# A change to a kernel

A Trainium2 kernel in Tile. Each change is traced through the code before it is run; then its result is given, and at the end why.

## The inputs

From the reference program:

~~~python
D_MODEL = 2048
BATCH = 1
SEQ = 1024
DEPTH = 1
D_MIX = D_MODEL
POOL_WIDTH = D_MIX // 2
SSM_WIDTH = D_MIX - POOL_WIDTH
POOL_WINDOWS = (2, 4, 8, 16)
N_POOL_GROUPS = len(POOL_WINDOWS)
POOL_GROUP = POOL_WIDTH // N_POOL_GROUPS
SSM_GROUP = 16
N_SSM_GROUPS = SSM_WIDTH // SSM_GROUP
SSM_STATE = 64
PLE_DIM = 256
EPS = 1e-6
DT_MIN = 1e-3
DT_MAX = 1e-1
A_RE_MAX = -1e-4
kernel_name = "hybrid_pool_s5_parallel_heads"
_drawn_inputs = setup_inputs
def setup_inputs(seed: int = 0) -> dict:
    key = jax.random.key(seed)
    ks = jax.random.split(key, 20)
    f32 = jnp.float32
    n = lambda k, shape, s: jax.random.normal(k, shape, f32) * s
    x = jax.random.normal(ks[0], (BATCH, SEQ, D_MODEL), f32)
    p = jax.random.normal(ks[1], (DEPTH, BATCH, SEQ, PLE_DIM), f32)
    norm_gain = 1.0 + n(ks[2], (DEPTH, D_MODEL), 0.02)
    w_in = n(ks[3], (DEPTH, D_MODEL, 2 * D_MIX), D_MODEL ** -0.5)
    w_pool = n(ks[4], (DEPTH, N_POOL_GROUPS, POOL_GROUP, POOL_GROUP), POOL_GROUP ** -0.5)
    pool_scale = 1.0 + n(ks[5], (DEPTH, POOL_WIDTH), 0.02)
    a_re = -0.5 + n(ks[6], (DEPTH, N_SSM_GROUPS, SSM_STATE), 0.01)
    a_im = (math.pi * jnp.arange(SSM_STATE, dtype=f32))[None, None, :] + n(
        ks[7], (DEPTH, N_SSM_GROUPS, SSM_STATE), 0.01)
    log_dt = jax.random.uniform(ks[8], (DEPTH, N_SSM_GROUPS), f32,
                                math.log(DT_MIN), math.log(DT_MAX))
    b_scale = (2.0 * SSM_GROUP) ** -0.5
    b_re = n(ks[9], (DEPTH, N_SSM_GROUPS, SSM_STATE, SSM_GROUP), b_scale)
    b_im = n(ks[10], (DEPTH, N_SSM_GROUPS, SSM_STATE, SSM_GROUP), b_scale)
    c_scale = SSM_STATE ** -0.5
    c_re = n(ks[11], (DEPTH, N_SSM_GROUPS, SSM_GROUP, SSM_STATE), c_scale)
    c_im = n(ks[12], (DEPTH, N_SSM_GROUPS, SSM_GROUP, SSM_STATE), c_scale)
    d_skip = n(ks[13], (DEPTH, SSM_WIDTH), 1.0)
    w_glu = n(ks[14], (DEPTH, SSM_WIDTH, 2 * SSM_WIDTH), SSM_WIDTH ** -0.5)
    w_out = n(ks[15], (DEPTH, D_MIX, D_MODEL), D_MIX ** -0.5)
    w_ple = n(ks[16], (DEPTH, PLE_DIM, D_MODEL), PLE_DIM ** -0.5)
    w_ple_gate = n(ks[17], (DEPTH, D_MODEL, D_MODEL), D_MODEL ** -0.5)
    final_gain = 1.0 + n(ks[18], (D_MODEL,), 0.02)
    return {"x": x, "p": p, "norm_gain": norm_gain, "w_in": w_in, "w_pool": w_pool,
            "pool_scale": pool_scale, "a_re": a_re, "a_im": a_im, "log_dt": log_dt,
            "b_re": b_re, "b_im": b_im, "c_re": c_re, "c_im": c_im, "d_skip": d_skip,
            "w_glu": w_glu, "w_out": w_out, "w_ple": w_ple, "w_ple_gate": w_ple_gate,
            "final_gain": final_gain}
def setup_inputs(seed=0):
    import zlib
    import numpy as np
    out = dict(_drawn_inputs(seed))
    spreads = {}
    factors = {'norm_gain': 5.666,
     'pool_scale': 22.026,
     'a_re': 64.0,
     'a_im': 41.92,
     'log_dt': 42.184,
     'b_re': 58.896,
     'b_im': 58.88,
     'c_re': 59.28,
     'c_im': 58.264,
     'final_gain': 8.054,
     'p': 7.946,
     'w_ple': 7.938,
     'w_ple_gate': 8.0}
    for name, (base, spread) in spreads.items():
        noise = np.random.default_rng([zlib.crc32(name.encode()), seed]).standard_normal(out[name].shape)
        drawn = base * np.exp(spread * noise) if base else spread * noise
        out[name] = __import__('jax').numpy.asarray(drawn.astype(out[name].dtype))
    for name, factor in factors.items():
        out[name] = (out[name] * factor).astype(out[name].dtype)
    return out
~~~

## The kernel

This version passes the check below. Parts that the changes do not touch are left out, as marked.

~~~python
from contextlib import ExitStack
import concourse.bass as bass
import concourse.tile as tile
from concourse import mybir
from concourse._compat import with_exitstack
from concourse.masks import make_identity
F32 = mybir.dt.float32
F32R = mybir.dt.float32r
I32 = mybir.dt.int32
AF = mybir.ActivationFunctionType
ALU = mybir.AluOpType
PSUM = bass.MemoryType.PSUM
DRAM = bass.MemoryType.DRAM
P = 128
L = 1024
HT = 512
D = 2048
KD = D // P
W = 1024
KW = W // P
G = 64
N = 64
C = 16
T = 8
NC = L // T
EPS = 1e-6
A_RE_MAX = -1e-4
MAGIC = 12582912.0
NW = 6
@with_exitstack
def hybrid_trunk(ctx: ExitStack, tc: tile.TileContext, x, p, norm_gain, w_in, w_pool, pool_scale,
                 a_re, a_im, log_dt, b_re, b_im, c_re, c_im, d_skip, w_glu, w_out, w_ple,
                 w_ple_gate, final_gain, out):
    nc = tc.nc
    sp = nc.sync
    dve = nc.vector
    act = nc.scalar
    pool = nc.gpsimd
    pe = nc.tensor
    x = x[0]
    p = p[0, 0]
    out = out[0]
    w_in = w_in[0].rearrange("(k p) c -> p k c", p=P)
    w_pool = w_pool[0]
# ... lines 45 to 48 left out
    cst = ctx.enter_context(tc.tile_pool(name="cst", bufs=1))
    s_p = ctx.enter_context(tc.tile_pool(name="s_p", bufs=32))
    q_p = ctx.enter_context(tc.tile_pool(name="q_p", bufs=2))
    r_p = ctx.enter_context(tc.tile_pool(name="r_p", bufs=3))
    w_p = ctx.enter_context(tc.tile_pool(name="w_p", bufs=NW))
    st_p = ctx.enter_context(tc.tile_pool(name="st_p", bufs=11))
    mm_p = ctx.enter_context(tc.tile_pool(name="mm_p", bufs=4, space=PSUM))
    aux_p = ctx.enter_context(tc.tile_pool(name="aux_p", bufs=4, space=PSUM))
    dr = ctx.enter_context(tc.tile_pool(name="dr", bufs=1, space=DRAM))
    ctx.enter_context(tc.manual_schedule())
    xT_d = dr.tile([D, L], F32, name="xT_d")
    u_d = dr.tile([W, T, NC], F32, name="u_d")
    g_d = dr.tile([W, T, NC], F32, name="g_d")
    sg_d = dr.tile([W, L], F32, name="sg_d")
    pg_d = dr.tile([W, L], F32, name="pg_d")
    ya_d = dr.tile([W, L], F32, name="ya_d")
    h_d = dr.tile([D, L], F32, name="h_d")
    B_d = dr.tile([P, G, P], F32, name="B_d")
    L_d = dr.tile([P, G, P], F32, name="L_d")
    K_d = dr.tile([G * C * P + P], F32, name="K_d")
    def st(dt=F32, shape=(P, HT), name="st"):
        return st_p.tile(list(shape), dt, tag="st", name=name)
    def slot(name):
        return s_p.tile([P, 2, HT], F32R, tag="S", name=name)
    def aux(name="aux"):
        return aux_p.tile([P, HT], F32, tag="aux", name=name)
    def f(ap):
        return ap.bitcast(F32)
    def tt(eng, o, a, b, op):
        eng.tensor_tensor(out=o, in0=a, in1=b, op=op)
    def ts(eng, o, a, s1, op0, s2=None, op1=None):
        if op1 is None:
            eng.tensor_scalar(out=o, in0=a, scalar1=s1, scalar2=None, op0=op0)
        else:
            eng.tensor_scalar(out=o, in0=a, scalar1=s1, scalar2=s2, op0=op0, op1=op1)
    def stt(o, a, s, b, op0, op1):
        dve.scalar_tensor_tensor(out=o, in0=a, scalar=s, in1=b, op0=op0, op1=op1)
    par = st(name="par")[0:40, 0:P]
    sp.dma_start(out=par[0:16], in_=norm_gain[0].rearrange("(k p) -> k p", p=P))
    sp.dma_start(out=par[16:32], in_=final_gain.rearrange("(k p) -> k p", p=P))
    sp.dma_start(out=par[32:40], in_=pool_scale[0].rearrange("(k p) -> k p", p=P))
    ident = cst.tile([P, P], F32, name="ident")
    make_identity(nc, ident)
    ones = cst.tile([P, P], F32, name="ones")
    dve.memset(ones, 1.0)
    inv = cst.tile([P, 16], F32, name="inv")
    for i in range(16):
        pool.memset(inv[:, i:i + 1], 1.0 / (i + 1))
    sgn = cst.tile([P, 2], F32, name="sgn")
    pool.memset(sgn[0:64, 0:1], -1.0)
    pool.memset(sgn[64:128, 0:1], 1.0)
    pool.memset(sgn[0:64, 1:2], 1.0)
    pool.memset(sgn[64:128, 1:2], -1.0)
    mhalf = cst.tile([P, 4], F32, name="mhalf")
    pool.memset(mhalf, -0.5)
    AR = cst.tile([P, 64], F32, name="AR")
    AI = cst.tile([P, 64], F32, name="AI")
    AR2 = cst.tile([P, 64], F32, name="AR2")
    AI2 = cst.tile([P, 64], F32, name="AI2")
    tA = cst.tile([P, 64], F32, name="tA")
    tB = cst.tile([P, 64], F32, name="tB")
    dT = cst.tile([16, G], F32, name="dT")
    parT = cst.tile([P, 40], F32, name="parT")
    mask = cst.tile([P, T], F32, name="mask")
    mk = st(name="mk")[0:T, 0:P]
    pool.memset(mk, 0.0)
    for i in range(T):
        pool.memset(mk.rearrange("p (c i) -> p c i", i=T)[0:T - i, :, i], 1.0)
    rstd = cst.tile([P, L], F32, tag="rs", name="rstd")
    ssq = cst.tile([P, 2, 4, 8], F32, name="ssq")
    rs4 = cst.tile([P, 2, 4], F32, name="rs4")
    chunks = []
    steps = []
    def chunk(ap, nk):
        chunks.append({"ap": ap, "nk": nk, "raw": None, "last": None})
        return len(chunks) - 1
    def step(ch, kk, mats, pre=(), post=()):
        chunks[ch]["last"] = len(steps)
        steps.append({"ch": ch, "kk": kk, "mats": mats, "pre": list(pre), "post": list(post),
                      "w": None, "nw": 1, "dur": 1.28 * len(mats)})
    def wide_step(ch, mats, post=()):
        if ch is not None:
            chunks[ch]["last"] = len(steps)
        steps.append({"ch": ch, "kk": None, "mats": mats, "pre": [], "post": list(post),
                      "w": None, "nw": 0 if ch is None else 2, "dur": 0.64 * len(mats)})
    acts = {}
    banks = {}
    bg = []
    clock = [0.0, 0.0]
    late = []
    def store(o, i, n=1):
        late.append([n, o, i])
    def emit_stores(every=False):
        for e in list(late):
            e[0] -= 1
            if e[0] < 0 or every:
                late.remove(e)
                sp.dma_start(out=e[1], in_=e[2])
    def load(c):
        ch = chunks[c]
        ch["raw"] = r_p.tile([P, 4, P], F32, tag="raw", name="raw")
        o = ch["raw"][:, 0:ch["nk"]]
        if len(ch["ap"].shape) == 2:
            o = o.rearrange("p a c -> p (a c)")
        sp.dma_start(out=o, in_=ch["ap"])
    def split(s):
        sd = steps[s]
        if sd["ch"] is None:
            return
        if sd["kk"] is None:
            raw = chunks[sd["ch"]]["raw"].rearrange("p a c -> p (a c)")
            sd["w"] = split_wide(raw)
            return
        raw = chunks[sd["ch"]]["raw"][:, sd["kk"]:sd["kk"] + 2]
        w = w_p.tile([P, 2, 2, P], F32R, tag="w", name="w")
        act.copy(out=w[:, 0], in_=raw)
        tt(dve, w[:, 1], raw, f(w[:, 0]), ALU.subtract)
        sd["w"] = w
    def split_wide(raw):
        hi, lo = (w_p.tile([P, 2, 2, P], F32R, tag="w", name="w").rearrange(
            "p a b c -> p (a b c)") for _ in range(2))
        act.copy(out=hi, in_=raw)
        tt(dve, lo, raw, f(hi), ALU.subtract)
        return hi, lo
    def run_mats(s):
        sd = steps[s]
        w = sd["w"]
        if sd["kk"] is None:
            for key, new, ak, cols, wk, start, stop in sd["mats"]:
                if start:
                    banks[key] = new()
                hi, lo = w or acts[wk]
                a = acts[ak]
                for j, (ai, b) in enumerate(((0, hi), (0, lo), (1, hi))):
                    pe.matmul(out=banks[key], lhsT=a[:, ai, cols], rhs=b, start=start and j == 0,
                              stop=stop and j == 2)
            return
        for key, ks, start, stop in sd["mats"]:
            if start:
                banks[key] = mm_p.tile([P, HT], F32, tag="mm", name="mm")
        for i in range(2):
            for j, (wi, ai) in enumerate(((0, 0), (0, 1), (1, 0))):
                for key, ks, start, stop in sd["mats"]:
                    a = acts[ks[i]]
                    pe.matmul(out=banks[key], lhsT=w[:, wi, i], rhs=a[:, ai],
                              start=start and i == 0 and j == 0, stop=stop and i == 1 and j == 2)
    SA = 4
    state = {"split": 0, "load": 0}
    def emit_loads():
        while state["load"] < len(chunks):
            c = state["load"]
            if c >= 3 and chunks[c - 3]["last"] >= state["split"]:
                return
            load(c)
            state["load"] += 1
    def emit(s):
        emit_loads()
        emit_stores()
        while (state["split"] <= min(s + SA, len(steps) - 1)
               and sum(d["nw"] for d in steps[s:state["split"] + 1]) <= NW):
            split(state["split"])
            state["split"] += 1
        sd = steps[s]
        for fn in sd["pre"]:
            fn()
        while clock[1] <= clock[0]:
            for g in list(bg):
                if next(g, "end") == "end":
                    bg.remove(g)
            clock[1] += 2.56
        run_mats(s)
        clock[0] += sd["dur"]
        for fn in sd["post"]:
            fn()
        sd["w"] = None
    def block(wap, ks, halves, akey, bkey, post):
        n = len(ks)
        for c0 in range(0, n, 4):
            nk = min(4, n - c0)
            ch = chunk(wap[:, c0:c0 + nk], nk)
            for kk in range(0, nk, 2):
                k = c0 + kk
                mats = [((bkey, h), [(akey(ks[k + i]), h) for i in range(2)], k == 0, k + 2 == n)
                        for h in halves]
                last = k + 2 == n
                step(ch, kk, mats, post=[(lambda h=h: post(h)) for h in halves] if last else ())
    xq = {}
    def x_load(h, j):
        if h and j < 6:
            xq[h, j] = s_p.tile([P, 4, 256], F32, tag="S", name="xs")
        else:
            if j % 4 == 0 or (h and j == 6):
                xq["t"] = q_p.tile([P, 4, 4, 256], F32, tag="Q", name="xq")
            xq[h, j] = xq["t"][:, j % 4]
        sp.dma_start(out=xq[h, j],
                     in_=x[h * HT:(h + 1) * HT, j * 256:(j + 1) * 256].rearrange(
                         "(t q) c -> q t c", q=P))
    def x_proc(h, j):
        xr = xq.pop((h, j))
        for d in range(2):
            k = 2 * j + d
            b = aux()
            for i in range(4):
                pe.transpose(b[:, i * P:(i + 1) * P], xr[:, i, d * P:(d + 1) * P], ident)
            xt = st(name="xt")
            act.copy(out=xt, in_=b)
            sl = slot("hn")
            acts[("hn", k), h] = sl
            ts(dve, sl[:, 0], xt, parT[:, k:k + 1], ALU.mult)
            stt(sl[:, 1], xt, parT[:, k:k + 1], f(sl[:, 0]), ALU.mult, ALU.subtract)
            store(xT_d[k * P:(k + 1) * P, h * HT:(h + 1) * HT], xt, 2)
        junk = st(name="junk")
        for i in range(4):
            act.activation(out=junk[:, 0:256], in_=xr[:, i], func=AF.Square,
                           accum_out=ssq[:, h, i, j:j + 1])
    def x_rstd_a(h):
        dve.tensor_reduce(out=rs4[:, h], in_=ssq[:, h], axis=mybir.AxisListType.X, op=ALU.add)
        ts(dve, rs4[:, h], rs4[:, h], 1.0 / D, ALU.mult, EPS, ALU.add)
        tt(pool, rs4[:, h], rs4[:, h], mhalf, ALU.pow)
    def x_rstd_d(h):
        dg = st(name="dg")
        for i in range(4):
            ts(dve, dg[:, i * P:(i + 1) * P], ident, rs4[:, h, i:i + 1], ALU.mult)
        xq["dg", h] = dg
    def x_rstd_b(h):
        b = aux()
        dg = xq.pop(("dg", h))
        for i in range(4):
            pe.matmul(out=b[:, i * P:(i + 1) * P], lhsT=ones, rhs=dg[:, i * P:(i + 1) * P],
                      start=True, stop=True)
        act.copy(out=rstd[:, h * HT:(h + 1) * HT], in_=b)
    def rs(h):
        return rstd[:, h * HT:(h + 1) * HT]
    def u_post(mb):
        def post(h):
            o = st(name="u")
            b = banks.pop((("u", mb), h))
            tt(dve, o.rearrange("p (t k) -> p k t", t=T), b.rearrange("p (k t) -> p k t", t=T),
               rs(h).rearrange("p (k t) -> p k t", t=T), ALU.mult)
            store(u_d[mb * P:(mb + 1) * P, :, h * 64:(h + 1) * 64],
                  o.rearrange("p (t k) -> p t k", t=T))
        return post
    def gate_post(nm, mb, dst):
        def post(h):
            a = st(name="ga")
            b = banks.pop(((nm, mb), h))
            tt(dve, a, b, rs(h), ALU.mult)
            s = st(name="gs")
            act.activation(out=s, in_=a, func=AF.Sigmoid)
            tt(pool if nm == "sg" else dve, s, s, a, ALU.mult)
            store(dst[mb * P:(mb + 1) * P, h * HT:(h + 1) * HT], s, 2)
        return post
    def hn_key(k):
        return ("hn", k)
    ALLK = list(range(KD))
    def in_cols(col):
        return w_in[:, :, col * P:(col + 1) * P]
    NH = 3
    for h in range(2):
        for c0 in range(0, KD, 4):
            chs = [chunk(in_cols(16 + mb)[:, c0:c0 + 4], 4) for mb in range(NH)]
            order = [(kk, mb) for kk in (0, 2) for mb in range(NH)]
            if c0 in (4, 8):
                order.sort(key=lambda a: a[1])
            for kk, mb in order:
                k = c0 + kk
                step(chs[mb], kk, [((("u", mb), h), [(("hn", k), h), (("hn", k + 1), h)],
                                    k == 0, k + 2 == KD)],
                     post=[lambda mb=mb, h=h: u_post(mb)(h)] if k + 2 == KD else ())
    for j in range(8):
        at = max(0, 3 * j - 4)
        steps[at]["pre"].append(lambda j=j: x_proc(0, j))
    for j in range(8):
        at = 3 * j + 3
        steps[at]["pre"].insert(0, lambda j=j: x_load(1, j))
        steps[at + 13]["pre"].append(lambda j=j: x_proc(1, j))
    steps[18]["pre"].append(lambda: x_rstd_a(0))
    steps[20]["pre"].append(lambda: x_rstd_d(0))
    steps[21]["pre"].append(lambda: x_rstd_b(0))
    steps[39]["pre"].append(lambda: x_rstd_a(1))
    steps[41]["pre"].append(lambda: x_rstd_d(1))
    steps[42]["pre"].append(lambda: x_rstd_b(1))
    for mb in range(NH, KW):
        block(in_cols(16 + mb), ALLK, (0, 1), hn_key, ("u", mb), u_post(mb))
    pr = {}
    def wait(n):
        for _ in range(n):
            yield
    def both(*gens):
        gens = list(gens)
        while gens:
            gens = [g for g in gens if next(g, "end") != "end"]
            yield
    def ss_prep():
        qa = q_p.tile([P, 4096], F32, tag="Q", name="qa")
        qb = q_p.tile([P, 4096], F32, tag="Q", name="qb")
        PR = qa[:, 0:576].rearrange("p (i g) -> p i g", i=9)
        PI = qa[:, 576:1152].rearrange("p (i g) -> p i g", i=9)
# ... lines 347 to 355 left out
        for j in range(2):
            sp.dma_start(out=nav[:, 0, j], in_=a_re[0])
            sp.dma_start(out=nav[:, 1, j], in_=a_im[0])
        sp.dma_start(out=na[0:64, 256:272], in_=d_skip[0].rearrange("(g c) -> g c", c=C))
        sp.dma_start(out=tmp[:, 0], in_=log_dt[0].partition_broadcast(P))
        nb = qb[0:64, 0:2048].rearrange("g (q c) -> g q c", c=C)
        for r, src in enumerate((b_re, b_im)):
            sp.dma_start(out=qb[0:64, r * 1024:(r + 1) * 1024],
                         in_=src[0].rearrange("g n c -> g (n c)"))
        yield
# ... lines 366 to 368 left out
        for r in range(2):
            pe.transpose(b[:, r * 64:(r + 1) * 64], na[0:64, r * 128:(r + 1) * 128],
                         ident[0:64, 0:64])
        pe.transpose(b[0:16, 128:192], na[0:64, 256:272], ident[0:64, 0:64])
        LR, LI, DT, MG, AN, K_, R_, E_, S_, CO, QR, QI, X1, X2 = (tmp[:, i] for i in range(1, 15))
        dve.tensor_copy(out=dT, in_=b[0:16, 128:192])
        ts(dve, LR, b[:, 0:64], A_RE_MAX, ALU.min)
        dve.tensor_copy(out=LI, in_=b[:, 64:128])
        for j in range(2):
            b = aux()
            for c in range(8):
                pe.transpose(b[:, c * 64:(c + 1) * 64], nb[:, :, 8 * j + c], ident[0:64, 0:64])
            bv = b.rearrange("p (c g) -> p g c", c=8)
            sl = slice(8 * j, 8 * j + 8)
            act.copy(out=pr["L1"][:, :, sl], in_=bv)
            dve.tensor_copy(out=pr["L2"][0:64, :, sl], in_=bv[64:128])
            dve.tensor_copy(out=pr["L2"][64:128, :, sl], in_=bv[0:64])
            yield
        def exp(o, a):
            ts(pool, R_, a, -87.0, ALU.max, 88.0, ALU.min)
            ts(pool, K_, R_, 1.4426950408889634, ALU.mult, MAGIC, ALU.add)
            ts(pool, K_, K_, MAGIC, ALU.subtract)
            for v in (-0.693359375, 2.12194440e-4):
                ts(pool, E_, K_, v, ALU.mult)
                tt(pool, R_, R_, E_, ALU.add)
            c = [1.0, 1.0, 1 / 2, 1 / 6, 1 / 24, 1 / 120, 1 / 720, 1 / 5040]
            ts(pool, E_, R_, c[7], ALU.mult)
            for i in range(6, 0, -1):
                ts(pool, E_, E_, c[i], ALU.add)
                tt(pool, E_, E_, R_, ALU.mult)
            ts(pool, K_, K_, 127.0, ALU.add, 8388608.0, ALU.mult)
            pool.tensor_copy(out=S_.bitcast(I32), in_=K_)
            ts(pool, E_, E_, 1.0, ALU.add)
            tt(pool, o, E_, S_, ALU.mult)
        tt(pool, X1, LR, LR, ALU.mult)
        tt(pool, X2, LI, LI, ALU.mult)
        tt(pool, X1, X1, X2, ALU.add)
        exp(DT, tmp[:, 0])
        yield from wait(4)
        dve.reciprocal(out=X1, in_=X1)
        tt(pool, X2, LR, DT, ALU.mult)
        exp(MG, X2)
        yield from wait(4)
        tt(pool, AN, LI, DT, ALU.mult)
        ts(pool, K_, AN, 0.15915494309189535, ALU.mult, MAGIC, ALU.add)
        ts(pool, K_, K_, MAGIC, ALU.subtract)
        for v in (-6.28125, -0.0019350051879882812, -3.019915981956753e-07):
# ... lines 416 to 461 left out
        def bc(v):
            return v.unsqueeze(2).to_broadcast([P, G, C])
# ... lines 464 to 472 left out
    def bc4(v, g0):
        return v[:, g0:g0 + 4].unsqueeze(2).to_broadcast([P, 4, T, C])
    def pw(v, g0, i0):
        return v[:, i0:i0 + T, g0:g0 + 4].rearrange("p i g -> p g i").unsqueeze(3).to_broadcast(
            [P, 4, T, C])
# ... lines 478 to 503 left out
        sp.dma_start(out=K_d[G * C * P:].unsqueeze(0), in_=z[0:1, 0:P])
# ... lines 505 to 563 left out
    V = {}
    def u_rows(dst, g0):
        sp.dma_start(out=dst.rearrange("p (g k) -> p g k", g=4),
                     in_=u_d.rearrange("(g c) t k -> (c t) g k", c=C)[:, g0:g0 + 4])
    def ss_v():
        for i in range(2):
            V[i] = q_p.tile([P, 64, 64], F32, tag="Q", name="V")
        tiles = {}
        def ld(g0):
            if g0 < G:
                bt = st(name="vb")
                ut = st(name="vu")
                sp.dma_start(out=bt.rearrange("p (g m) -> p g m", g=4), in_=B_d[:, g0:g0 + 4])
                u_rows(ut, g0)
                tiles[g0] = bt, ut
        ld(0)
        yield
        ld(4)
        yield
        for g0 in range(0, G, 4):
            ld(g0 + 8)
            bt, ut = tiles.pop(g0)
            b = aux()
            for i in range(4):
                pe.matmul(out=b[:, i * P:(i + 1) * P], lhsT=bt[:, i * P:(i + 1) * P],
                          rhs=ut[:, i * P:(i + 1) * P], start=True, stop=True)
            n = 0
            bv = b.rearrange("p (c e k) -> p c e k", c=2, e=2)
            for e in range(2):
                for r in range(2):
                    for hf in range(2):
                        o = V[hf][e * 64:e * 64 + 64, :, r * 32 + g0 // 2:r * 32 + g0 // 2 + 2]
                        i = bv[r * 64:r * 64 + 64, :, e, hf * 64:hf * 64 + 64]
                        if n % 2:
                            dve.tensor_copy(out=o.rearrange("p k c -> p c k"), in_=i)
                        else:
                            act.copy(out=o.rearrange("p k c -> p c k"), in_=i)
                        n += 1
            yield
    def cmul(eng, cur, prev, ar, ai, t1, t2):
        tt(eng, t1, prev, ar, ALU.mult)
        n = len(prev.shape)
        a, b = ("p (r c) -> p r c", 1) if n == 2 else ("p k (r c) -> p k r c", 2)
        sw = prev.rearrange(a, r=2)
        sw = sw[:, ::-1] if n == 2 else sw[:, :, ::-1]
        tt(eng, t2.rearrange(a, r=2), sw, ai.rearrange(a, r=2), ALU.mult)
        tt(eng, cur, cur, t1, ALU.add)
        tt(eng, cur, cur, t2, ALU.add)
    def bulk(eng, cur, prev):
        n = cur.shape[1]
        t1 = st(name="t1")[:, 0:n * 64].rearrange("p (k c) -> p k c", c=64)
        t2 = st(name="t2")[:, 0:n * 64].rearrange("p (k c) -> p k c", c=64)
        cmul(eng, cur, prev, AR.unsqueeze(1).to_broadcast([P, n, 64]),
             AI.unsqueeze(1).to_broadcast([P, n, 64]), t1, t2)
    def ss_scan():
        for j in range(8):
            v = V[j // 4][:, (j % 4) * 16:(j % 4) * 16 + 16]
            bulk(pool if j % 2 else dve, v[:, 1::2], v[:, 0::2])
            yield
        yield
        for k in range(3, NC, 2):
            prev = V[(k - 2) // 64][:, (k - 2) % 64]
            cur = V[k // 64][:, k % 64]
            cmul(dve, cur, prev, AR2, AI2, tA, tB)
            if k % 16 == 15:
                a = k - 15
                v = V[a // 64]
                a %= 64
                if a:
                    bulk(pool, v[:, a:a + 16:2], v[:, a - 1:a + 14:2])
                else:
                    bulk(pool, v[:, 2:16:2], v[:, 1:14:2])
                    if k > 64:
                        bulk(pool, v[:, 0:1], V[0][:, 63:64])
            if k % 4 == 3:
                yield
        yield
    def ss_y():
        tiles = {}
        def ld(g0):
            if g0 >= G:
                return
            lt, ttl, ut, sv = (st(name=nm) for nm in ("yl", "yt", "yu", "ys"))
            sp.dma_start(out=lt.rearrange("p (g m) -> p g m", g=4), in_=L_d[:, g0:g0 + 4])
            kr = K_d[g0 * C * P:]
            sp.dma_start(out=ttl.rearrange("p (g m) -> p g m", g=4),
                         in_=bass.AP(tensor=kr.tensor, offset=kr.offset,
                                     ap=[[C, P], [C * P, 4], [1, P]]))
            u_rows(ut, g0)
            tiles[g0] = lt, ttl, ut, sv
        def mask_t(g0):
            lt, tr, ut, sv = tiles[g0]
            tm = st(name="ytm")
            tt(pool, tm.rearrange("p (g c i) -> p g i c", g=4, i=T),
               tr.rearrange("p (g i c) -> p g i c", g=4, i=T),
               mask.unsqueeze(1).unsqueeze(3).to_broadcast([P, 4, T, C]), ALU.mult)
            tiles[g0] = lt, tm, ut, sv
        def shift(g0):
# ... lines 662 to 666 left out
            for e in range(2):
                dve.memset(sv[:, e, :, 0:1], 0.0)
                for r in range(2):
                    for hf in range(2):
# ... lines 671 to 674 left out
                        if n % 2:
                            dve.tensor_copy(out=o, in_=i)
                        else:
                            act.copy(out=o, in_=i)
                        n += 1
        ld(0)
        shift(0)
        yield
        mask_t(0)
        yield
        for g0 in range(0, G, 4):
            lt, ttl, ut, sv = tiles.pop(g0)
            b = aux()
            for i in range(4):
                o = b[:, i * P:(i + 1) * P]
                pe.matmul(out=o, lhsT=ttl[:, i * P:(i + 1) * P], rhs=ut[:, i * P:(i + 1) * P],
                          start=True, stop=False)
                pe.matmul(out=o, lhsT=lt[:, i * P:(i + 1) * P], rhs=sv[:, i * P:(i + 1) * P],
                          start=False, stop=True)
            del lt, ttl, ut, sv
            ld(g0 + 4)
            shift(g0 + 4)
            q = st(name="yq")
            act.activation(out=q, in_=b, func=AF.Square)
            c0 = 1.5957691216057308
            ts(dve, q, q, c0 * 0.044715, ALU.mult, c0, ALU.add)
            tt(dve, q, q, b, ALU.mult)
            act.activation(out=q, in_=q, func=AF.Sigmoid)
            tt(dve, q, q, b, ALU.mult)
            store(g_d.rearrange("(g c) t k -> (c t) g k", c=C)[:, g0:g0 + 4],
                  q.rearrange("p (g k) -> p g k", g=4))
            yield
            if g0 + 4 < G:
                mask_t(g0 + 4)
            yield
    def ssm():
        yield from ss_prep()
        yield from both(ss_b(), ss_l())
        yield
        yield from ss_v()
        yield from ss_scan()
        yield from ss_y()
    steps[40]["pre"].append(lambda: bg.append(ssm()))
    for mb in range(KW):
        block(in_cols(24 + mb), ALLK, (0, 1), hn_key, ("sg", mb), gate_post("sg", mb, sg_d))
    for mb in range(KW):
        block(in_cols(8 + mb), ALLK, (0, 1), hn_key, ("pg", mb), gate_post("pg", mb, pg_d))
    pw_t = {}
    def pool_start(gi):
        pw_t["f", gi] = q_p.tile([P, 4, L], F32, tag="Q", name="pf")
    def v_post(mb):
        def post(h):
            if ("f", mb // 2) not in pw_t:
                pool_start(mb // 2)
            b = banks.pop((("pi", mb), h))
            v = pw_t["f", mb // 2][:, mb % 2, h * HT:(h + 1) * HT]
            tt(dve, v, b, rs(h), ALU.mult)
        return post
    def pool_win(gi, m):
        ft = pw_t["f", gi]
# ... lines 735 to 739 left out
        while sh < w:
            dst = ft[:, 2 + i % 2]
            tt(pool, dst[:, sh:], src[:, sh:], src[:, :L - sh], ALU.add)
            pool.tensor_copy(out=dst[:, 0:sh], in_=src[:, 0:sh])
            src = dst
# ... lines 745 to 752 left out
        if m == 0:
            pw_t["r", gi] = q_p.tile([P, 2, 2, L], F32R, tag="Q", name="pd")
        o = pw_t["r", gi]
        for h in range(2):
            act.copy(out=o[:, m, 0, h * HT:(h + 1) * HT], in_=dst[:, h * HT:(h + 1) * HT])
            tt(dve, o[:, m, 1, h * HT:(h + 1) * HT], dst[:, h * HT:(h + 1) * HT],
               f(o[:, m, 0, h * HT:(h + 1) * HT]), ALU.subtract)
            acts[("pd", 2 * gi + m), h] = o[:, m, :, h * HT:(h + 1) * HT]
            yield
    pgt = {}
    def pg_load(mb):
        for h in range(2):
            pgt[mb, h] = st(name="pgt")
            sp.dma_start(out=pgt[mb, h], in_=pg_d[mb * P:(mb + 1) * P, h * HT:(h + 1) * HT])
    def ya_post(mb):
        def post(h):
            b = banks.pop((("pm", mb), h))
            g = pgt.pop((mb, h))
            stt(g, b, parT[:, 32 + mb:33 + mb], g, ALU.mult, ALU.mult)
            store(ya_d[mb * P:(mb + 1) * P, h * HT:(h + 1) * HT], g)
        return post
    def in_block(mb, halves=(0, 1)):
        block(in_cols(mb), ALLK, halves, hn_key, ("pi", mb), v_post(mb))
        if 1 in halves:
            steps[-1]["post"].append(lambda: bg.append(pool_win(mb // 2, mb % 2)))
    def pool_mm(gi):
        for m in range(2):
            mb = 2 * gi + m
            s0 = len(steps)
            wv = w_pool[gi].rearrange("(k q) c -> q k c", q=P)[:, :, m * P:(m + 1) * P]
            block(wv, [2 * gi, 2 * gi + 1], (0, 1), lambda k: ("pd", k), ("pm", mb), ya_post(mb))
            steps[s0 - 1]["pre"].append(lambda mb=mb: pg_load(mb))
# ... lines 785 to 794 left out
    pool_mm(0)
    i_last0 = len(steps)
    in_block(2, (1,))
    in_block(3, (1,))
    i_last1 = len(steps)
    ygt = {}
    def gT_load(ct, h):
        t = st(name="gt")
        sp.dma_start(out=t.rearrange("p (t k) -> p t k", t=T),
                     in_=g_d[ct * P:(ct + 1) * P, :, h * 64:(h + 1) * 64])
        ygt[ct, h] = t
    def gT_split(ct, h):
        t = ygt.pop((ct, h)).rearrange("p (t k) -> p t k", t=T)[:, ::-1]
        sl = slot("g")
        acts[("g", ct), h] = sl
        hi = sl[:, 0].rearrange("p (k t) -> p t k", t=T)
        lo = sl[:, 1].rearrange("p (k t) -> p t k", t=T)
        act.copy(out=hi, in_=t)
        tt(dve, lo, t, f(hi), ALU.subtract)
    def glu_post_b(j):
        def post(h):
            b = banks.pop((("gb", j), h))
            s = st(name="sb")
            act.activation(out=s, in_=b, func=AF.Sigmoid)
            tt(pool, s, s, ygt.pop(("sg", j, h)), ALU.mult)
            ygt["s", j, h] = s
        return post
    def glu_post_a(j):
        def post(h):
            a = banks.pop((("ga", j), h))
            s = ygt.pop(("s", j, h))
            tt(dve, s, a, s, ALU.mult)
            sl = slot("yb")
            acts[("yb", j), h] = sl
            act.copy(out=sl[:, 0], in_=s)
            tt(dve, sl[:, 1], s, f(sl[:, 0]), ALU.subtract)
        return post
    def sg_load(j, h):
        ygt["sg", j, h] = st(name="sgt")
        sp.dma_start(out=ygt["sg", j, h], in_=sg_d[j * P:(j + 1) * P, h * HT:(h + 1) * HT])
    GK = list(range(KW))
    def glu(j, halves):
        s0 = len(steps)
        block(w_glu[:, :, W + j * P:W + (j + 1) * P], GK, halves, lambda k: ("g", k), ("gb", j),
              glu_post_b(j))
        block(w_glu[:, :, j * P:(j + 1) * P], GK, halves, lambda k: ("g", k), ("ga", j),
              glu_post_a(j))
        for h in halves:
            steps[s0]["pre"].append(lambda h=h: sg_load(j, h))
# ... lines 844 to 854 left out
        at = i_last0 - 8 + 3 * i // 2
# ... lines 856 to 858 left out
    def ya_load(ct, h):
        yat[ct, h] = st(name="yat")
        sp.dma_start(out=yat[ct, h], in_=ya_d[ct * P:(ct + 1) * P, h * HT:(h + 1) * HT])
    def ya_split(ct, h):
        t = yat.pop((ct, h))
        if h == 0:
            if ct % 4 == 0:
                yat["q", ct // 4] = q_p.tile([P, 4, 2, HT], F32R, tag="Q", name="yaq")
            sl = yat["q", ct // 4][:, ct % 4]
        else:
            sl = slot("ya")
        acts[("ya", ct), h] = sl
        act.copy(out=sl[:, 0], in_=t)
        tt(dve, sl[:, 1], t, f(sl[:, 0]), ALU.subtract)
# ... lines 873 to 876 left out
    def xt_load(mb, h):
        xtl[mb, h] = st(name="xtl")
        sp.dma_start(out=xtl[mb, h], in_=xT_d[mb * P:(mb + 1) * P, h * HT:(h + 1) * HT])
    def h_post(mb):
        def post(h):
            b = banks.pop((("h", mb), h))
            t = xtl.pop((mb, h))
            tt(dve, t, b, t, ALU.add)
            store(h_d[mb * P:(mb + 1) * P, h * HT:(h + 1) * HT], t)
        return post
    YK = [("ya", k) for k in range(KW)] + [("yb", k) for k in range(KW)]
    def o_block(mb, halves):
        block(w_out[:, :, mb * P:(mb + 1) * P], YK, halves, lambda k: k, ("h", mb), h_post(mb))
        for h in halves:
            steps[-3]["pre"].append(lambda h=h: xt_load(mb, h))
    i_c = len(steps)
    for h in range(2):
        for mb in range(3):
# ... lines 895 to 898 left out
    for mb in range(3, KD - 3):
# ... lines 900 to 902 left out
        for mb in range(KD - 3, KD):
# ... lines 904 to 906 left out
    def h_load(k, h):
        hl[k, h] = st(name="hl")
        sp.dma_start(out=hl[k, h], in_=h_d[k * P:(k + 1) * P, h * HT:(h + 1) * HT])
    def h_split(k, h):
        t = hl.pop((k, h))
        sl = slot("h")
        acts[("h", k), h] = sl
        act.copy(out=sl[:, 0], in_=t)
        tt(dve, sl[:, 1], t, f(sl[:, 0]), ALU.subtract)
    def p_load(k, h):
        hl["p", k, h] = st(name="pl")
        sp.dma_start(out=hl["p", k, h].rearrange("q (t c) -> q t c", t=4),
                     in_=p[h * HT:(h + 1) * HT, k * P:(k + 1) * P].rearrange(
                         "(t q) c -> q t c", q=P))
    def p_proc(k, h):
        t = hl.pop(("p", k, h))
        b = aux()
        for i in range(4):
            pe.transpose(b[:, i * P:(i + 1) * P], t[:, i * P:(i + 1) * P], ident)
        sl = slot("p")
        acts[("p", k), h] = sl
        act.copy(out=sl[:, 0], in_=b)
        tt(dve, sl[:, 1], b, f(sl[:, 0]), ALU.subtract)
    fin = {}
    o4 = cst.tile([P, 2, 4], F32, name="o4")
    CG = 4
    GW = D // CG
    def fg_load():
        t = cst.tile([P, L], F32, tag="rs", name="fg")
        sp.dma_start(out=t, in_=final_gain[0:L].partition_broadcast(P))
        fin["fg"] = [t[:, 0:GW], t[:, GW:]] + [st(name="fg") for _ in range(2)]
        for i in range(2):
            sp.dma_start(out=fin["fg"][2 + i],
                         in_=final_gain[L + i * GW:L + (i + 1) * GW].partition_broadcast(P))
    def nat(h, tb):
        return fin["nat", h][tb // 2][:, tb % 2]
    def hs_pre(k, h):
        hs = st(name="hs")
        a = acts[("h", k), h]
        tt(pool, hs, f(a[:, 0]), f(a[:, 1]), ALU.add)
        fin["hs", k, h] = hs
    def back(k, h):
        if k == 0:
            fin["nat", h] = [q_p.tile([P, 2, D], F32, tag="Q", name="nat") for _ in range(2)]
        hs = fin.pop(("hs", k, h))
        if k % 4 == 0:
            fin["b"] = [aux("bk") for _ in range(4)]
        for tb in range(4):
            pe.transpose(fin["b"][tb][:, (k % 4) * P:(k % 4 + 1) * P],
                         hs[:, tb * P:(tb + 1) * P], ident)
    def back_copy(cg, h):
        for tb in range(4):
            o = nat(h, tb)[:, cg * GW:(cg + 1) * GW]
            if tb % 2:
                dve.tensor_copy(out=o, in_=fin["b"][tb])
            else:
                act.copy(out=o, in_=fin["b"][tb])
        del fin["b"]
    def sig(cg, h, tb):
        s = fin["s", tb] = st(name="sig")
        act.activation(out=s, in_=banks.pop(("dg", cg, h, tb)), func=AF.Sigmoid)
    def join(cg, h, tb):
        s = fin["s", tb]
        tt(dve, s, banks.pop(("dp", cg, h, tb)), s, ALU.mult)
        o = nat(h, tb)[:, cg * GW:(cg + 1) * GW]
        tt(dve, o, s, o, ALU.add)
    def squares(cg, h, tb):
        o = nat(h, tb)[:, cg * GW:(cg + 1) * GW]
        act.activation(out=fin.pop(("s", tb)), in_=o, func=AF.Square,
                       accum_out=ssq[:, h, tb, cg:cg + 1])
        if not (h and cg == CG - 1):
            tt(pool, o, o, fin["fg"][cg], ALU.mult)
    def norm(h, tb):
        r = o4[:, h, tb:tb + 1]
        dve.tensor_reduce(out=r, in_=ssq[:, h, tb, 0:CG], axis=mybir.AxisListType.X, op=ALU.add)
        ts(dve, r, r, 1.0 / D, ALU.mult, EPS, ALU.add)
        tt(pool, r, r, mhalf[:, 0:1], ALU.pow)
        return r
    def final(h):
        for tb in range(4):
            r = norm(h, tb)
            for j in range(2):
                o = nat(h, tb)[:, j * 1024:(j + 1) * 1024]
                if j:
                    act.activation(out=o, in_=o, func=AF.Identity, scale=r)
                else:
                    ts(dve, o, o, r, ALU.mult)
            store(out[h * HT + tb * P:h * HT + (tb + 1) * P], nat(h, tb))
            yield
    def last(tb):
        h, n = 1, nat(1, tb)
        r = norm(h, tb)
# ... lines 999 to 1006 left out
    def wide(cg, h):
        return w_ple_gate[:, :, cg * GW:(cg + 1) * GW]
    def tok(tb):
        return slice(tb * P, (tb + 1) * P)
    def mm():
        return mm_p.tile([P, HT], F32, tag="mm", name="mm")
    def embed(cg, h):
        for k in range(2):
            wide_step(chunk(w_ple[:, k, cg * GW:(cg + 1) * GW], 4),
                      [(("dp", cg, h, tb), aux, (("p", k), h), tok(tb), None, k == 0, k == 1)
                       for tb in range(4)])
    for h in range(2):
        for cg in range(CG):
            s0 = len(steps)
            if h and cg == CG - 1:
                break
            for k in range(KD):
                wide_step(chunk(w_ple_gate[:, k, cg * GW:(cg + 1) * GW], 4),
                          [(("dg", cg, h, tb), mm, (("h", k), h), tok(tb), None, k == 0,
                            k == KD - 1) for tb in range(4)],
                          post=[lambda tb=tb, cg=cg, h=h: sig(cg, h, tb) for tb in range(4)]
                          if k == KD - 1 else ())
            embed(cg, h)
            steps[-1]["post"].extend([lambda tb=tb, cg=cg, h=h: join(cg, h, tb)
                                      for tb in range(4)])
            at = s0 + (9 if h and cg == 0 else 2)
            for i in range(4):
                k = 4 * cg + i
                steps[at + i]["pre"].append(lambda k=k, h=h: hs_pre(k, h))
                steps[at + i + 1]["pre"].append(lambda k=k, h=h: back(k, h))
            steps[at + 5]["pre"].append(lambda cg=cg, h=h: back_copy(cg, h))
    i_e = len(steps)
    cg = CG - 1
    for tb in range(4):
        for c0 in range(0, KD, 4):
            wide_step(None, [(("dg", cg, 1, tb), mm, (("h", c0 + i), 1), tok(tb), ("wl", c0 + i),
                              c0 + i == 0, c0 + i == KD - 1) for i in range(4)],
                      post=[lambda tb=tb: sig(cg, 1, tb), lambda tb=tb: join(cg, 1, tb), lambda tb=tb: squares(cg, 1, tb),
                            lambda tb=tb: last(tb)][:4 if tb else 1] if c0 == 12 else ())
        if tb == 0:
            embed(cg, 1)
            steps[-1]["post"].extend([lambda: join(cg, 1, 0), lambda: squares(cg, 1, 0),
                                      lambda: last(0)])
    for i in range(4):
        k = 4 * cg + i
# ... lines 1052 to 1059 left out
    def wl_load(k):
        wl[k] = st(name="wlr")
        sp.dma_start(out=wl[k], in_=w_ple_gate[:, k, cg * GW:])
    def wl_split(k):
        raw = wl.pop(k)
        if k < 14:
            sl = slot("wl")
            hi, lo = sl[:, 0], sl[:, 1]
        elif k == 14:
            hi, lo = st(F32R, name="wlh"), st(F32R, name="wll")
        else:
            acts["wl", k] = split_wide(raw)
            return
        acts["wl", k] = hi, lo
        act.copy(out=hi, in_=raw)
        tt(dve, lo, raw, f(hi), ALU.subtract)
    i_d1 = i_d + 18 * CG
    for k in range(KD):
        at = i_d1 + 2 + 3 * k if k < 14 else i_d1 + 48 + 2 * (k - 14)
        steps[at]["pre"].append(lambda k=k: wl_load(k))
        steps[min(at + 3, i_e) if k < 15 else i_e]["pre"].append(lambda k=k: wl_split(k))
    steps[i_d + 6]["pre"].append(fg_load)
    steps[i_d1 + 2]["pre"].append(lambda: bg.append(final(0)))
    for k in range(2):
        steps[i_c2 + 4 * k]["pre"].append(lambda k=k: p_load(k, 0))
        steps[i_c2 + 4 * k + 3]["pre"].append(lambda k=k: p_proc(k, 0))
    for k in range(KD):
        at = i_c2 + 8 + k if k < 6 else i_c2 + 24 + 1 + k
        steps[at]["pre"].append(lambda k=k: h_load(k, 0))
        steps[at + 3]["pre"].append(lambda k=k: h_split(k, 0))
    for k in range(2):
        steps[i_d1 - 12 + 2 * k]["pre"].append(lambda k=k: p_load(k, 1))
        steps[i_d1 - 9 + 2 * k]["pre"].append(lambda k=k: p_proc(k, 1))
    for k in range(KD):
        at = i_d + 10 + 3 * k if k < 14 else i_d1 - 13 + (k - 14) * 2
        steps[at]["pre"].append(lambda k=k: h_load(k, 1))
        steps[at + 2]["pre"].append(lambda k=k: h_split(k, 1))
    for j in range(2):
        x_load(0, j)
    b0 = aux()
    pe.transpose(b0[:, 0:40], par, ident[0:40, 0:40])
    pe.transpose(b0[:, 40:48], mk, ident[0:T, 0:T])
    dve.tensor_copy(out=parT, in_=b0[:, 0:40])
    dve.tensor_copy(out=mask, in_=b0[:, 40:48])
    emit_loads()
    for j in range(2, 8):
        x_load(0, j)
    for s in range(len(steps)):
        emit(s)
    assert not bg, "state-space work left over"
    emit_stores(True)
_INS = ["x", "p", "norm_gain", "w_in", "w_pool", "pool_scale", "a_re", "a_im", "log_dt", "b_re",
        "b_im", "c_re", "c_im", "d_skip", "w_glu", "w_out", "w_ple", "w_ple_gate", "final_gain"]
_OUTS = [((1, 1024, 2048), "float32")]
def kernel(**inputs):
    import numpy as _np
    import concourse.bacc as _bacc
    import concourse.tile as _tile
    from concourse import mybir as _mybir
    from concourse.bass_utils import run_bass_kernel_spmd as _run
    nc = _bacc.Bacc("TRN2", target_bir_lowering=False, num_devices=1)
    arrays, args = {}, []
    for name in _INS:
        a = _np.ascontiguousarray(inputs[name])
        arrays[f"in_{name}_dram"] = a
        args.append(nc.dram_tensor(f"in_{name}_dram", a.shape, _mybir.dt.from_np(a.dtype),
                                   kind="ExternalInput").ap())
    for i, (shape, dtype) in enumerate(_OUTS):
        dt = _mybir.dt.from_np(_np.dtype(dtype))
        args.append(nc.dram_tensor(f"out_{i}_dram", shape, dt, kind="ExternalOutput").ap())
    with _tile.TileContext(nc) as tc:
        hybrid_trunk(tc, *args)
    r = _run(nc, [arrays], core_ids=[0])
    got = tuple(r.results[0][f"out_{i}_dram"] for i in range(len(_OUTS)))
    return got[0]
~~~

## The check

Each version is built for the chip and then run in the instruction-level simulator with its race detector on. The run must end, and the outputs must be finite and agree with the reference within bounds. A version can fail by a data race, a semaphore race, a deadlock, NaN or inf, wrong values, a read of memory that it has not written, or a refusal by the build. The simulator fills memory that was never written with NaN and refuses most reads of bytes that still belong to an earlier tile. Tile gives a tile its slot at its first write; tiles of one tag take their slots in the order in which the code first writes them, while other ready work may be reordered; a deadlock over slots is found when the kernel is built.

## Change 1, to the kernel above

~~~diff
--- before.py
+++ after.py
@@ -26,6 +26,8 @@
 EPS = 1e-6
 A_RE_MAX = -1e-4
 MAGIC = 12582912.0
+S0 = 36
+X0, X1, X2 = 4, 6, 8
 NW = 6
 @with_exitstack
 def hybrid_trunk(ctx: ExitStack, tc: tile.TileContext, x, p, norm_gain, w_in, w_pool, pool_scale,
@@ -83,10 +85,6 @@
             eng.tensor_scalar(out=o, in0=a, scalar1=s1, scalar2=s2, op0=op0, op1=op1)
     def stt(o, a, s, b, op0, op1):
         dve.scalar_tensor_tensor(out=o, in0=a, scalar=s, in1=b, op0=op0, op1=op1)
-    par = st(name="par")[0:40, 0:P]
-    sp.dma_start(out=par[0:16], in_=norm_gain[0].rearrange("(k p) -> k p", p=P))
-    sp.dma_start(out=par[16:32], in_=final_gain.rearrange("(k p) -> k p", p=P))
-    sp.dma_start(out=par[32:40], in_=pool_scale[0].rearrange("(k p) -> k p", p=P))
     ident = cst.tile([P, P], F32, name="ident")
     make_identity(nc, ident)
     ones = cst.tile([P, P], F32, name="ones")
@@ -115,7 +113,7 @@
     for i in range(T):
         pool.memset(mk.rearrange("p (c i) -> p c i", i=T)[0:T - i, :, i], 1.0)
     rstd = cst.tile([P, L], F32, tag="rs", name="rstd")
-    ssq = cst.tile([P, 2, 4, 8], F32, name="ssq")
+    ssq = cst.tile([P, 2, 4, 9], F32, name="ssq")
     rs4 = cst.tile([P, 2, 4], F32, name="rs4")
     chunks = []
     steps = []
@@ -206,6 +204,11 @@
         emit_stores()
         while (state["split"] <= min(s + SA, len(steps) - 1)
                and sum(d["nw"] for d in steps[s:state["split"] + 1]) <= NW):
+            ch = steps[state["split"]]["ch"]
+            if ch is not None and ch >= state["load"]:
+                emit_loads()
+                if ch >= state["load"]:
+                    break
             split(state["split"])
             state["split"] += 1
         sd = steps[s]
@@ -234,22 +237,29 @@
                 step(ch, kk, mats, post=[(lambda h=h: post(h)) for h in halves] if last else ())
     xq = {}
     def x_load(h, j):
-        if h and j < 6:
-            xq[h, j] = s_p.tile([P, 4, 256], F32, tag="S", name="xs")
+        def ld(o, c, n):
+            sp.dma_start(out=o, in_=x[h * HT:(h + 1) * HT, c:c + n].rearrange(
+                "(t q) c -> q t c", q=P))
+        if h and j == 7:
+            xq[h, j] = [st(name="xl").rearrange("p (t c) -> p t c", t=4) for _ in range(2)]
+            for d in range(2):
+                ld(xq[h, j][d], j * 256 + d * P, P)
+            return
+        if h:
+            t = s_p.tile([P, 4, 256], F32, tag="S", name="xs")
         else:
-            if j % 4 == 0 or (h and j == 6):
+            if j % 4 == 0:
                 xq["t"] = q_p.tile([P, 4, 4, 256], F32, tag="Q", name="xq")
-            xq[h, j] = xq["t"][:, j % 4]
-        sp.dma_start(out=xq[h, j],
-                     in_=x[h * HT:(h + 1) * HT, j * 256:(j + 1) * 256].rearrange(
-                         "(t q) c -> q t c", q=P))
+            t = xq["t"][:, j % 4]
+        xq[h, j] = [t[:, :, 0:P], t[:, :, P:]]
+        xq["w", h, j] = t
+        ld(t, j * 256, 256)
     def x_proc(h, j):
-        xr = xq.pop((h, j))
-        for d in range(2):
+        for d, xr in enumerate(xq[h, j]):
             k = 2 * j + d
             b = aux()
             for i in range(4):
-                pe.transpose(b[:, i * P:(i + 1) * P], xr[:, i, d * P:(d + 1) * P], ident)
+                pe.transpose(b[:, i * P:(i + 1) * P], xr[:, i], ident)
             xt = st(name="xt")
             act.copy(out=xt, in_=b)
             sl = slot("hn")
@@ -257,12 +267,21 @@
             ts(dve, sl[:, 0], xt, parT[:, k:k + 1], ALU.mult)
             stt(sl[:, 1], xt, parT[:, k:k + 1], f(sl[:, 0]), ALU.mult, ALU.subtract)
             store(xT_d[k * P:(k + 1) * P, h * HT:(h + 1) * HT], xt, 2)
+    def x_sq(h, j):
         junk = st(name="junk")
+        xr = xq.pop((h, j))
+        if h and j == 7:
+            for i in range(4):
+                for d in range(2):
+                    act.activation(out=junk[:, 0:P], in_=xr[d][:, i], func=AF.Square,
+                                   accum_out=ssq[:, h, i, j + d:j + d + 1])
+            return
+        w = xq.pop(("w", h, j))
         for i in range(4):
-            act.activation(out=junk[:, 0:256], in_=xr[:, i], func=AF.Square,
+            act.activation(out=junk[:, 0:256], in_=w[:, i], func=AF.Square,
                            accum_out=ssq[:, h, i, j:j + 1])
     def x_rstd_a(h):
-        dve.tensor_reduce(out=rs4[:, h], in_=ssq[:, h], axis=mybir.AxisListType.X, op=ALU.add)
+        dve.tensor_reduce(out=rs4[:, h], in_=ssq[:, h, :, 0:8 + h], axis=mybir.AxisListType.X, op=ALU.add)
         ts(dve, rs4[:, h], rs4[:, h], 1.0 / D, ALU.mult, EPS, ALU.add)
         tt(pool, rs4[:, h], rs4[:, h], mhalf, ALU.pow)
     def x_rstd_d(h):
@@ -303,31 +322,47 @@
     ALLK = list(range(KD))
     def in_cols(col):
         return w_in[:, :, col * P:(col + 1) * P]
-    NH = 3
+    def u_raw(mb):
+        o = xq["u", mb] = st(name="u")
+        dve.tensor_copy(out=o.rearrange("p (t k) -> p k t", t=T),
+                        in_=banks.pop((("u", mb), 0)).rearrange("p (k t) -> p k t", t=T))
+    def u_scale(mb):
+        o = xq.pop(("u", mb))
+        ov = o.rearrange("p (t k) -> p t k", t=T)
+        tt(dve, ov, ov, rs(0).rearrange("p (k t) -> p t k", t=T), ALU.mult)
+        store(u_d[mb * P:(mb + 1) * P, :, 0:64], ov)
+    NH = 4
+    first = {}
     for h in range(2):
         for c0 in range(0, KD, 4):
-            chs = [chunk(in_cols(16 + mb)[:, c0:c0 + 4], 4) for mb in range(NH)]
-            order = [(kk, mb) for kk in (0, 2) for mb in range(NH)]
+            cols = [in_cols(16 + mb)[:, c0:c0 + 4] for mb in range(NH)]
             if c0 in (4, 8):
-                order.sort(key=lambda a: a[1])
-            for kk, mb in order:
+                chs = {(kk, mb): (c, kk) for mb in range(NH)
+                       for c in [chunk(cols[mb], 4)] for kk in (0, 2)}
+            else:
+                chs = {(kk, mb): (chunk(cols[mb][:, kk:kk + 2], 2), 0) for kk in (0, 2)
+                       for mb in range(NH)}
+            for kk, mb in chs:
                 k = c0 + kk
-                step(chs[mb], kk, [((("u", mb), h), [(("hn", k), h), (("hn", k + 1), h)],
-                                    k == 0, k + 2 == KD)],
-                     post=[lambda mb=mb, h=h: u_post(mb)(h)] if k + 2 == KD else ())
-    for j in range(8):
-        at = max(0, 3 * j - 4)
-        steps[at]["pre"].append(lambda j=j: x_proc(0, j))
-    for j in range(8):
-        at = 3 * j + 3
-        steps[at]["pre"].insert(0, lambda j=j: x_load(1, j))
-        steps[at + 13]["pre"].append(lambda j=j: x_proc(1, j))
-    steps[18]["pre"].append(lambda: x_rstd_a(0))
-    steps[20]["pre"].append(lambda: x_rstd_d(0))
-    steps[21]["pre"].append(lambda: x_rstd_b(0))
-    steps[39]["pre"].append(lambda: x_rstd_a(1))
-    steps[41]["pre"].append(lambda: x_rstd_d(1))
-    steps[42]["pre"].append(lambda: x_rstd_b(1))
+                first.setdefault((h, k // 2), len(steps))
+                last = k + 2 == KD
+                step(*chs[kk, mb], [((("u", mb), h), [(("hn", k), h), (("hn", k + 1), h)],
+                                     k == 0, last)],
+                     post=[lambda mb=mb, h=h: u_post(mb)(h) if h else u_raw(mb)] if last else ())
+    for (h, j), at in first.items():
+        at = max(1, at - X1)
+        if h or j:
+            steps[at]["pre"].append(lambda h=h, j=j: x_proc(h, j))
+        steps[at + 1]["pre"].append(lambda h=h, j=j: x_sq(h, j))
+        if h or j >= X0:
+            steps[max(1, at - X2)]["pre"].append(lambda h=h, j=j: x_load(h, j))
+    for h in range(2):
+        at = first[h, 7] - 4
+        steps[at]["pre"].append(lambda h=h: x_rstd_a(h))
+        steps[at + 2]["pre"].append(lambda h=h: x_rstd_d(h))
+        steps[at + 4]["pre"].append(lambda h=h: x_rstd_b(h))
+    for mb in range(NH):
+        steps[max(first[1, 0], first[0, 7] - X1 + 8) + mb]["pre"].append(lambda mb=mb: u_scale(mb))
     for mb in range(NH, KW):
         block(in_cols(16 + mb), ALLK, (0, 1), hn_key, ("u", mb), u_post(mb))
     pr = {}
@@ -714,7 +749,7 @@
         yield from ss_v()
         yield from ss_scan()
         yield from ss_y()
-    steps[40]["pre"].append(lambda: bg.append(ssm()))
+    steps[S0]["pre"].append(lambda: bg.append(ssm()))
     for mb in range(KW):
         block(in_cols(24 + mb), ALLK, (0, 1), hn_key, ("sg", mb), gate_post("sg", mb, sg_d))
     for mb in range(KW):
@@ -1094,16 +1129,20 @@
         at = i_d + 10 + 3 * k if k < 14 else i_d1 - 13 + (k - 14) * 2
         steps[at]["pre"].append(lambda k=k: h_load(k, 1))
         steps[at + 2]["pre"].append(lambda k=k: h_split(k, 1))
-    for j in range(2):
+    x_load(0, 0)
+    par = st(name="par")[0:40, 0:P]
+    sp.dma_start(out=par[0:16], in_=norm_gain[0].rearrange("(k p) -> k p", p=P))
+    sp.dma_start(out=par[16:32], in_=final_gain.rearrange("(k p) -> k p", p=P))
+    sp.dma_start(out=par[32:40], in_=pool_scale[0].rearrange("(k p) -> k p", p=P))
+    emit_loads()
+    for j in range(1, X0):
         x_load(0, j)
     b0 = aux()
     pe.transpose(b0[:, 0:40], par, ident[0:40, 0:40])
     pe.transpose(b0[:, 40:48], mk, ident[0:T, 0:T])
     dve.tensor_copy(out=parT, in_=b0[:, 0:40])
     dve.tensor_copy(out=mask, in_=b0[:, 40:48])
-    emit_loads()
-    for j in range(2, 8):
-        x_load(0, j)
+    x_proc(0, 0)
     for s in range(len(steps)):
         emit(s)
     assert not bg, "state-space work left over"
~~~

### Trace

1. The hunks in order.
 - Module constants `S0 = 36` and `X0, X1, X2 = 4, 6, 8`.
 - The `par` loads move to the end of the trace (tag `st`).
 - `ssq` grows from 8 to 9 columns.
 - `emit` gains a load-on-demand branch with a `break`.
 - `x_load` gives lists of two [P,4,128] views; h=1 j=7 goes into two `st` tiles, and h=1 j=0..6 goes into tag `S`.
 - `x_proc` is split into `x_proc` and `x_sq`. `x_rstd_a` reduces `0:8 + h`.
 - `u_raw` and `u_scale` are new. `NH` becomes 4, with chunks of `nk` 2 where `c0` is 0 or 12.
 - The placement comes from `first`; `ssm` starts at `S0`; the startup order changes.

2. Names. `X1, X2` are also unpacked in `ss_prep`, but as that function's locals, so the globals serve the placement loop. `last = k + 2 == KD` binds a boolean in the trunk's scope, and the lambdas call `last(0)`. `def last(tb)` comes after that loop and before any `emit`, so the name is the function when called.

3. Step numbers. Each `c0` gives 8 steps, 32 per half.
 - `first[0, j]` = 0, 4, 8, 9, 16, 17, 24, 28; h=1 adds 32.
 - `x_proc(0, j)`: j=0 at startup, then steps 1, 2, 3, 10, 11, 18, 22.
 - `x_proc(1, j)`: 26, 30, 34, 35, 42, 43, 50, 54. `x_sq` follows one step later, with (0,0) at step 2.
 - Loads: (0,4..7) at 2, 3, 10, 14; (1,0..7) at 18, 22, 26, 27, 34, 35, 42, 46.
 Each load precedes its `x_proc` by 8 steps, and each `x_proc` precedes its first matmul step: step 4 needs j=1 from step 1, step 60 needs j=7 from step 54.

4. Startup: is `parT` written before `x_proc(0, 0)`? `dve.tensor_copy(out=parT, ...)` is traced before it, and `par` gets its three DMAs before `pe.transpose(b0[:, 0:40], par, ...)`. `mk` is still memset beforehand. Tile tracks these dependencies.

5. Chunks and `raw` (3 slots). Before step 0 chunks 0, 1, 2 are loaded. `emit(0)` splits 0, 1, 2; index 3 has `ch >= state["load"]`, so `emit_loads` runs again. Chunk 3 asks whether `chunks[0]["last"]` = 0 is at least 3; it is not, so 3, 4, 5 load, and their slots' readers are already traced. Could `break` leave step s without `w`? Chunks are now strictly sequential in steps, so chunk c-3 ends before the first step of c and `emit_loads` always reaches c. The half chunks fill `raw[:, 0:2]` and are read with kk 0; the mb-major ones fill 4 and use kk 0 and 2. Nothing unwritten is read.

6. PSUM. Four keys `("u", mb), 0` take the 4 `mm` slots at steps 0..3, with start at k=0 and stop at k=14. `u_raw` pops them in the posts of steps 28..31. Steps 32..35 open the h=1 banks after those copies, and posts 60..63 free them before step 64. Every group has its own bank, so one group's `first_mm` cannot clear another's bits, which the Trainium skill's PSUM page warns about within one bank.

7. `u_raw` writes `p (t k)` from `p (k t)`, the layout that `u_post` used. `u_scale` runs at 32 + mb, in place, with `rs(0)` permuted to t, k. `rs(0)` is written by `x_rstd_b(0)` at step 28. The h=1 `u_post` at 60 follows `x_rstd_b(1)` in the pre of step 60. The values match.

8. Squares. `x_rstd_a(0)` at step 24 follows `x_sq(0, 7)` at 23; columns 0..7 are written. For h=1, `x_rstd_a(1)` at 56 follows `x_sq(1, 7)` at 55, where `j + d` writes columns 7 and 8. Column 8 of h=0 stays unwritten, but `0:8 + h` reads 0:8 there; later reads use `0:CG`.

9. Slots of `S` (32). At step 42 there are 26 `hn` slots after `x_proc(1, 4)`, plus xs 4, 5, 6: 29. At step 50 there are 30 plus xs 6: 31. At step 54 all xs have their readers traced, so 32 fits exactly.

10. `Q` (2). The first `xq` tile ends at `x_sq(0, 3)`, step 4, and the second at `x_sq(0, 7)`, step 23. `qa` and `qb` come at step 36 or later; h=1 no longer holds a `Q` tile.

11. `st` (11). A store with n=2 is issued three steps later. At step 3 six `xt` are pending plus a junk. At step 35: u2, u3, four `xt` and a junk, 7. From 46 to 55 two `xl` are held beside two to four `xt`. Can a first write need a slot whose last reader is traced later? The visible counts stay under 11. `ss_b` and `ss_l` are partly left out; `ss_prep` has at least 11 yields, one per two narrow steps, so those generators start around step 58 or later, when `xl` is gone.

12. `S0`. Does `ss_v` still read `u_d` after its stores? The u phase ends at 64·1.28 + 32·2.56 = 163.84, the same as the earlier 48·1.28 + 40·2.56. Step 36 starts at 46.08 instead of 51.20, so the state-space work is two rounds earlier. The last rows (mb 7) are stored at step 97, clock 166.4, about 47 rounds after the start. `ss_v` first loads rows of mb 7 at its `ld(56)`, 14 rounds in, so it must begin at about round 33 or later. The visible `ss_prep` yields, its hidden tail, and `both(ss_b(), ss_l())` come first. `ss_prep`, `ss_b` and `ss_l` are partly left out, so the exact count cannot be formed; the printed lines show no early read.

13. Space. S 131072, Q 32768, r 6144, w 12288, st 22528: 204800 bytes. Printed `cst`: 512+512+64+32+32+1536+256+160+32+4096+288+32+32 = 7584. The sum is 212384, against about 212,800. The growth is 32 bytes in `ssq`; about 400 bytes remain.

14. Operands. `pe.transpose(..., xr[:, i], ident)` reads [P,128] F32 from SBUF at unit step. The reduction input [P,4,8] of stride 9 is an ordinary VectorE read. The copy out of PSUM has one PSUM input. The two `xl` DMAs take contiguous 512-byte runs. All are legal.

15. Weighing. No printed line shows a fault. The riskiest access is the earlier `ss_v` read of `u_d`, two rounds nearer its last store; the order of `yield from ss_prep()` and `yield from both(ss_b(), ss_l())` before `ss_v` is what closes it, with some count hidden. Next is `S` at exactly 32, closed by `x_sq(1, 6)` at step 51. The forecast is a pass.

Verdict before the run: it passes the check (chance of passing: 83 in 100).

### Result

The version passed the check.

## Why change 1 passed

A near version deadlocked:

~~~text
DeadlockException: Deadlock detected!
Tile xq_1040 (needed by I-1041, InstDMACopy from kernel.py::245) is waiting for a slot of tag 'Q' of pool 'q_p' (bufs=2); all of that tag's slots are held by qa_989, qb_990.
If the tiles on a line above must be live at the same time, raise bufs= for their tag or give some of them another tag.
  line 1154, in kernel: with _tile.TileContext(nc) as tc:
~~~

From that version to this one (the hunks that bear on the fault; 4 others are left out):

~~~diff
--- before.py
+++ after.py
@@ -237,20 +238,27 @@
     xq = {}
     def x_load(h, j):
-        if h and j < 6:
-            xq[h, j] = s_p.tile([P, 4, 256], F32, tag="S", name="xs")
+        def ld(o, c, n):
+            sp.dma_start(out=o, in_=x[h * HT:(h + 1) * HT, c:c + n].rearrange(
+                "(t q) c -> q t c", q=P))
+        if h and j == 7:
+            xq[h, j] = [st(name="xl").rearrange("p (t c) -> p t c", t=4) for _ in range(2)]
+            for d in range(2):
+                ld(xq[h, j][d], j * 256 + d * P, P)
+            return
+        if h:
+            t = s_p.tile([P, 4, 256], F32, tag="S", name="xs")
         else:
-            if j % 4 == 0 or (h and j == 6):
+            if j % 4 == 0:
                 xq["t"] = q_p.tile([P, 4, 4, 256], F32, tag="Q", name="xq")
-            xq[h, j] = xq["t"][:, j % 4]
-        sp.dma_start(out=xq[h, j],
-                     in_=x[h * HT:(h + 1) * HT, j * 256:(j + 1) * 256].rearrange(
-                         "(t q) c -> q t c", q=P))
+            t = xq["t"][:, j % 4]
+        xq[h, j] = [t[:, :, 0:P], t[:, :, P:]]
+        xq["w", h, j] = t
+        ld(t, j * 256, 256)
     def x_proc(h, j):
-        xr = xq[h, j]
-        for d in range(2):
+        for d, xr in enumerate(xq[h, j]):
             k = 2 * j + d
             b = aux()
             for i in range(4):
-                pe.transpose(b[:, i * P:(i + 1) * P], xr[:, i, d * P:(d + 1) * P], ident)
+                pe.transpose(b[:, i * P:(i + 1) * P], xr[:, i], ident)
             xt = st(name="xt")
             act.copy(out=xt, in_=b)
@@ -735,5 +750,5 @@
         yield from ss_scan()
         yield from ss_y()
-    steps[40]["pre"].append(lambda: bg.append(ssm()))
+    steps[S0]["pre"].append(lambda: bg.append(ssm()))
     for mb in range(KW):
         block(in_cols(24 + mb), ALLK, (0, 1), hn_key, ("sg", mb), gate_post("sg", mb, sg_d))
~~~

The risky place is tag `"Q"`, which has two slots. `ss_prep` takes both at its first round, as `qa` and `qb`, and goes on using them over many later rounds.

In the near version `x_load` still ran `if j % 4 == 0 or (h and j == 6)` and put x block (1, 6) into a new `xq` tile of tag `"Q"`. By change 1's placement lines that load is traced at step 42 (the near version's own are not printed), but `ssm` starts at `steps[40]`. So `xq_1040` came after `qa_989` and `qb_990`, which is what the message says. The cycle itself is likely this: the waiting DMA holds up later `sp` loads in traced order, and the matmul work they feed is traced ahead of the rest of the state-space work that must free `qa` and `qb`.

In the passing version blocks (1, 0) to (1, 6) take tag `"S"`, and (1, 7) takes two `st` tiles, so no x block of half 1 asks for `"Q"`. The second `xq` tile is last read by `x_sq(0, 7)` at step 23, before `S0 = 36`.

The kernel before the change also used `"Q"` for (1, 6), but loaded it at step 21 and processed (1, 6) and (1, 7) at steps 34 and 37, all before step 40. The rule that decides comes from the message: a tile whose tag's slots are all held must wait for one to be freed.

On a chip. No chip run of this version is shown, and a pass in the simulator leaves that open.

The trace in hindsight. Step 10 decided it: "h=1 no longer holds a `Q` tile", with the last `xq` reader at step 23 and `qa` at 36 or later. Step 9's 32 `S` slots recount correctly and cover the tag that took block (1, 6); block (1, 7) went to `st`.

Step 11 is false in one count: "beside two to four `xt`" from 46 to 55. The (1, 5) stores are issued at step 46 and only (1, 6) and (1, 7) follow, so at most two `xt` are pending there. Step 1 misplaces the `par` loads: they move to the startup lines before the `emit` loop, not to the end of the trace.

Steps 11 and 12 rested partly on left-out lines of `ss_prep`, `ss_b` and `ss_l`. The pass settles their doubts for the simulator: the `st` slots suffice and `ss_v` reads `u_d` after its stores. It also settles the fit in step 13.

To carry over. When a change moves loads later or background work earlier, list for each small tag the step of every first write and last reader, and check that no foreground tile asks for a slot while a long-lived background phase still holds them all.
